# A change to a kernel

A Trainium2 kernel in raw Bass. Each change is traced through the code before it is run; then its result is given, and at the end why.

## The inputs

From the reference program:

~~~python
D_MODEL = 1024
BATCH = 1
SEQ = 256
DEPTH = 2
DEC_BATCH = 1
DEC_SEQ = 64
PAST_LEN = 128
CHUNK = 64
Q_BLOCK = 128
HEAD_DIM = 64
MIX_WIDTH = D_MODEL
H_MEM = 4
MEM_WIDTH = H_MEM * HEAD_DIM
SELF_WIDTH = MIX_WIDTH - MEM_WIDTH
H_A = SELF_WIDTH // (2 * HEAD_DIM)
H_B = SELF_WIDTH // HEAD_DIM
N_MEM = 256
N_BUCKETS = 32
REL_MAX_DIST = 128
D_FF = ((8 * D_MODEL // 3 + 127) // 128) * 128
N_A = DEPTH // 2
N_B = DEPTH - N_A
EPS = 1e-6
NEG_INF = -1e30
SCALE = HEAD_DIM ** -0.5
kernel_name = 'yoco_diff_fox_streaming_step'
~~~

The reference program's inputs, by name, type and shape:

~~~text
x_prompt: float32 [1, 256, 1024]
x_sample: float32 [1, 64, 1024]
mem_prompt: float32 [1, 256, 1024]
cache_a_k: float32 [1, 1, 128, 6, 2, 64]
cache_a_v: float32 [1, 1, 128, 6, 128]
cache_b_k: float32 [1, 128, 12, 64]
cache_b_v: float32 [1, 128, 12, 64]
cache_b_logf: float32 [1, 128, 12]
cache_mem_k: float32 [2, 1, 256, 4, 64]
cache_mem_v: float32 [2, 1, 256, 4, 64]
rel_table: float32 [32, 6]
g_ffn1: float32 [2, 1024]
w_ffn1_in: float32 [2, 1024, 5632]
w_ffn1_out: float32 [2, 2816, 1024]
g_attn: float32 [2, 1024]
g_ffn2: float32 [2, 1024]
w_ffn2_in: float32 [2, 1024, 5632]
w_ffn2_out: float32 [2, 2816, 1024]
w_out: float32 [2, 1024, 1024]
g_mem: float32 [2, 1024]
w_mkv: float32 [2, 1024, 512]
g_qm: float32 [2, 64]
g_km: float32 [2, 64]
w_in_a: float32 [1, 1024, 2560]
g_qa: float32 [1, 64]
g_ka: float32 [1, 64]
lam_q1: float32 [1, 64]
lam_k1: float32 [1, 64]
lam_q2: float32 [1, 64]
lam_k2: float32 [1, 64]
g_sub: float32 [1, 128]
w_in_b: float32 [1, 1024, 1024]
g_qb: float32 [1, 64]
g_kv: float32 [1024]
w_kv: float32 [1024, 1548]
b_f: float32 [12]
g_kb: float32 [64]
~~~

## The kernel

This version passes the check below. Parts that the changes do not touch are left out, as marked.

~~~python
import math
from contextlib import ExitStack
import concourse.bass as bass
import numpy as np
from concourse import mybir
F32 = mybir.dt.float32
F32R = mybir.dt.float32r
ALU = mybir.AluOpType
ACT = mybir.ActivationFunctionType
AX = mybir.AxisListType
P = 128
D = 1024
KD = D // P
D_FF = 2816
KF = D_FF // P
ROWS_P, ROWS_S, PAST, N_MEM = 256, 64, 128, 256
R = ROWS_P + ROWS_S
HD = 64
H_A, H_B, H_MEM = 6, 12, 4
# ... lines 20 to 47 left out
HNORM = {"mkv0": (0, 2, 0), "mkv1": (1, 2, 2), "pa_q": (2, 6, 4), "pa_k": (3, 8, 10), "sub": (4, 6, None),
# ... lines 49 to 61 left out
def offsets(sizes):
    at, table = 0, {}
    for name, n in sizes:
        table[name] = (at, n)
        at += n
    return table, at
# ... lines 68 to 71 left out
def attention_units(layer):
    units = []
    for t in range(6):
        if layer == 0:
            units.append(dict(kind="diff", tile=t, q=[t] * 5, segs=CHUNKED,
# ... lines 77 to 79 left out
        units.append(dict(kind="fox", tile=t, q=[t] * 5, segs=CHUNKED,
# ... lines 81 to 83 left out
    units.append(dict(kind="mem_s", tile=6, q=[6, 7], segs=[(4, 0, 0, 0, 256), (4, 1, 0, 512, 256)],
                      turn=[(0, 0, 0), (128, 1, 0), (512, 0, 128), (640, 1, 128)], turned=(256, 256)))
    for t in (6, 7):
        units.append(dict(kind="mem", tile=t, q=[t] * 4,
                          segs=[(c, c // 2, 256 * (c % 2), 256 * c, 256) for c in range(4)],
# ... lines 89 to 95 left out
EW = 1024
DEC = 832
DEC_HI = 640
def encoder_kernel(nc, a):
    ctx = ExitStack()
    with ctx:
        def sb(name, shape, dt=F32, where=ctx):
            return where.enter_context(nc.sbuf_tensor(name, shape, dt))
        def sem(name):
            return ctx.enter_context(nc.semaphore(name))
# ... lines 106 to 109 left out
        with ExitStack() as region:
            ew = sb("ew", [P, 3, EW], F32, region)
# ... lines 112 to 175 left out
        sm = sb("sm", [P, 2, 5])
        rc = sb("rc", [P, 2, 5])
        lf = sb("lf", [P, 3, H_B])
        lf8 = sb("lf8", [P, 4, H_B])
        lf8_hi = sb("lf8_hi", [P, 3 * H_B + P], F32R)
        lf8_lo = sb("lf8_lo", [P, 3 * H_B + P], F32R)
        zT = qk[0:H_B, 13, :]
        scratch = nc.dram_tensor("bias_scratch", [64, H_A, NREL + 1], F32, kind="Internal").ap()
        banks = [ctx.enter_context(nc.psum_tensor(f"bank{i}", [P, 512], F32)) for i in range(6)]
        aux = [banks[4], banks[5]]
        OB = ctx.enter_context(nc.psum_tensor("outs", [P, 1024], F32))
        MS, HS = OB[:, 0:512], OB[:, 512:1024]
        def part(array, offsets, name):
            o, n = offsets[name]
            return array[:, o:o + n]
        ident, gain, ones_d, epsc = (part(early, EARLY_AT, n) for n in ("ident", "gain", "ones_d", "eps"))
        selq, selo, spread = (part(select, SELECT_AT, n) for n in ("selq", "selo", "spread"))
        causal, zero, bfb, clf = (part(late, LATE_AT, n) for n in ("causal", "zero", "bf", "clf"))
        def out_tile_of(t):
            return qk[:, t if t < 6 else t + 6, :]
        def pair_of(column):
            return spread[:, column * P:(column + 1) * P]
        landed = [sem(f"landed{s}") for s in range(2)]
        hi_ready = [sem(f"hi_ready{s}") for s in range(2)]
        lo_ready = [sem(f"lo_ready{s}") for s in range(2)]
        half_used = sem("half_used")
        acc_ready = sem("acc_ready")
        acc_free = sem("acc_free")
        xn_hi = sem("xn_hi")
        xn_lo = sem("xn_lo")
        sq_ready = sem("sq_ready")
        ssum_step = sem("ssum_step")
        ms_ready = sem("ms_ready")
        root = sem("root")
        r_ready = sem("r_ready")
        hsq_ready = sem("hsq_ready")
        hsq_raw = sem("hsq_raw")
        hlo_ready = sem("hlo_ready")
        hstat = sem("hstat")
        hr_ready = sem("hr_ready")
        aux_ready = sem("aux_ready")
        aux_free = sem("aux_free")
        silu_out = sem("silu_out")
        hid_ready = sem("hid_ready")
        hh_ready = sem("hh_ready")
        hl_ready = sem("hl_ready")
        s_ready = sem("s_ready")
        s_taken = sem("s_taken")
# ... lines 224 to 229 stand in the diff
        av_done = sem("av_done")
        o_taken = sem("o_taken")
        mix_hi = sem("mix_hi")
        mix_lo = sem("mix_lo")
        sub_square = sem("sub_square")
        sub_stat = sem("sub_stat")
        sub_row = sem("sub_row")
        sub_scaled = sem("sub_scaled")
        sub_hi = sem("sub_hi")
        sub_lo = sem("sub_lo")
        zeroed = sem("zeroed")
        d_turns = sem("d_turns")
        dec_hi = sem("dec_hi")
        lf_step = sem("lf_step")
        lf_act = sem("lf_act")
        lf_ready = sem("lf_ready")
        wf_hi_ready = sem("wf_hi_ready")
        wf_lo_ready = sem("wf_lo_ready")
        lam_sum = sem("lam_sum")
        lam_exp = sem("lam_exp")
        trel_ready = sem("trel_ready")
        bias_in = sem("bias_in")
        dve_chain = sem("dve_chain")
        d_mem = [sem(f"d_mem{q}") for q in range(4)]
        d_piece = [sem(f"d_piece{q}") for q in range(3)]
        piece_hi = sem("piece_hi")
        piece_lo = sem("piece_lo")
        d_early = sem("d_early")
        d_x = sem("d_x")
        d_const = sem("d_const")
        d_cache_a = sem("d_cache_a")
        d_cache_b = sem("d_cache_b")
        d_scratch = sem("d_scratch")
        d_bias = sem("d_bias")
        d_out = sem("d_out")
        const_loads = [(select, a["select"]), (late, a["late"]), (hot, a["hot"]), (table, a["table"]),
                       (lamv, a["lamv"])]
        CONST = 16 * len(const_loads)
        weights = {"mkv0": a["w_mkv"][0:2], "mkv1": a["w_mkv"][2:4], "pa": a["w_in_a"], "pb": a["w_in_b"],
                   "kv": a["w_kv"], "wo0": a["w_out"][0:4], "wo1": a["w_out"][4:8],
                   "in0": a["w_ffn1_in"][0:22], "in1": a["w_ffn2_in"][0:22],
                   "in2": a["w_ffn1_in"][22:44], "in3": a["w_ffn2_in"][22:44],
                   "out0": a["w_ffn1_out"][0:16], "out1": a["w_ffn2_out"][0:16],
                   "out2": a["w_ffn1_out"][16:32], "out3": a["w_ffn2_out"][16:32]}
        block = ctx.enter_context(nc.Block())
        @block.sync
        def _(sp):
# ... lines 277 to 308 left out
            for layer in range(2):
                st = f"mkv{layer}"
                sp.wait_ge(aux_free, AUX0[st] + 4)
                store(a["o_mkT"][layer].rearrange("(k p) r -> p k r", p=P), kmT[:, layer])
                store(a["o_mv"][layer].rearrange("(k p) r -> p k r", p=P), vm[:, layer])
# ... lines 314 to 349 left out
        def _(pe):
            mm = nc.tensor.matmul
            def product(acc, slot, col, cols, ks, nk, mhi, mlo, start, stop, each=None):
                for q in range(nk):
# ... lines 354 to 359 left out
                    last = mm(acc, wl, mhi(ks[q]), start=False, stop=stop and q == nk - 1)
                return last
# ... lines 362 to 385 left out
            def head_broadcast(hn, f0, w, tiles=None):
                idx, s_n, _ = HNORM[hn]
# ... lines 388 to 392 left out
            def turn_values(f0, src, tiles, chunks):
                f = f0
                for lo, n in chunks:
                    for v0 in range(0, tiles, 4):
                        wait_aux(f)
                        for v in range(v0, min(v0 + 4, tiles)):
                            last = nc.tensor.transpose(aux[f % 2][0:n, (v - v0) * P:(v - v0 + 1) * P],
                                                       src[:, v, lo:lo + n], ident[:])
                        last.then_inc(aux_ready, 1)
                        f += 1
                return f
            def projection(stage, w, groups, tiles, xin=(xhi, xlo), norm_at=0, after=None):
                n0, t0, x0 = PAIR0[stage], TILE0[stage], XN0[stage]
                for j in range(tiles):
                    pair, slot, col = j // 4, (j // 2) % 2, j % 2
                    if col == 0 and not (j == 0 and stage == "mkv0"):
                        pe.wait_ge(lo_ready[slot], n0 + pair + 1)
# ... lines 410 to 426 left out
            def ffn_in(stage, stats=None, tail=None):
                n0, t0, x0 = PAIR0[stage], TILE0[stage], XN0[stage]
                def body(i, first, after=None):
                    for j in range(4):
                        slot, col = j // 2, j % 2
                        if col == 0:
                            pe.wait_ge(lo_ready[slot], n0 + i + 1)
# ... lines 434 to 456 left out
            def ffn_out(stage):
                n0, t0 = PAIR0[stage], TILE0[stage]
                h0 = {"out0": 0, "out1": KF, "out2": 2 * KF, "out3": 3 * KF}[stage]
                def body(i, first):
                    for q in range(2):
                        for slot in range(2):
                            pe.wait_ge(lo_ready[slot], n0 + 2 * i + q + 1)
                            if slot == 0:
                                wait_acc(t0 + 2 * i + q, 2)
                            each = None
                            if first and q == 0:
                                def each(k, slot=slot):
                                    pe.wait_ge(hl_ready, h0 + slot * (KF // 2) + k + 1)
                            last = product(banks[q][:, 0:R], slot, 0, P,
                                           range(slot * (KF // 2), KF), KF // 2,
                                           lambda k: hhi[:, k, :], lambda k: hlo[:, k, :],
                                           slot == 0, slot == 1, each)
                            last.then_inc(acc_ready if slot else half_used, 1)
                body(0, True)
                with pe.Fori(1, 4) as i:
                    body(i, False)
            def attention(layer, after_first=None):
                units, u0 = UNITS[layer], NU * layer
                def scores(i):
                    if i >= len(units):
                        return
                    unit, u = units[i], u0 + i
                    pair = banks[2 * (u % 2):2 * (u % 2) + 2]
                    last_of = {seg[1]: n for n, seg in enumerate(unit["segs"])}
                    for n, (c, b, at, _, keys) in enumerate(unit["segs"]):
                        first = n == 0 or unit["segs"][n - 1][1] != b
                        if first and u >= 2:
                            pe.wait_ge(s_taken, 2 * (u - 2) + b + 1)
                        qt, out = unit["q"][n], pair[b][:, at:at + keys]
                        stationary = qz[:, qt, c, :]
                        fox = unit["kind"] == "fox"
                        if fox and first:
                            lo, w = (0, 384) if b == 0 else (384, 448)
                            mm(pair[b][:, 0:w], pair_of(unit["tile"]), dec[:, lo:lo + w], start=True, stop=False)
                        t = unit["tile"]
                        if unit["kind"] == "mem":
                            last = mm(out, stationary, kmT[:, layer, t - 6, :], start=True, stop=True)
                        elif unit["kind"] == "mem_s":
                            last = mm(out, stationary, cmk[:, qt - 6, :], start=True, stop=True)
                        else:
                            k = kbT[:, t, :] if fox else qk[:, 6 + t, :]
                            if c < 4:
                                last = mm(out, stationary, k[:, 0:keys], start=not fox, stop=not fox or last_of[b] == n)
                            else:
                                mm(out[:, 0:PAST], stationary, ckT[:, t, :], start=not fox, stop=not fox)
                                last = mm(out[:, PAST:keys], stationary, k[:, ROWS_P:R], start=not fox, stop=True)
                        if last_of[b] == n:
# ... lines 509 to 524 stand in the diff
                        else:
                            last = nc.tensor.transpose(aux[b][:, to:to + P], ew[:, e, at:at + P], ident[:])
                    last.then_inc(pt_ready, 1)
                def values(i):
                    unit, u = units[i], u0 + i
                    t, w = unit["tile"], pt[:, u % 2, :]
                    pe.wait_ge(pt_first, u + 1)
                    pe.wait_ge(pt_second, u + 1)
                    if u >= 1:
                        pe.wait_ge(o_taken, u)
                    own = slice(t * P, (t + 1) * P)
                    if unit["kind"] == "mem_s":
                        for q in range(2):
                            for c in range(2):
                                last = mm(OB[:, q * P:(q + 1) * P], cmv[:, c, q * P:(q + 1) * P],
                                          w[:, 512 * c + q * P:512 * c + (q + 1) * P], start=c == 0, stop=c == 1)
                    elif unit["kind"] == "mem":
                        own = slice((t - 6) * P, (t - 5) * P)
                        mm(OB[:, 0:512], vm[:, layer, 0, own], w[:, 0:512], start=True, stop=False)
                        last = mm(OB[:, 0:512], vm[:, layer, 1, own], w[:, 512:1024], start=False, stop=True)
                    else:
                        q = HD if unit["kind"] == "diff" else P
                        mm(OB[:, 0:4 * q], vrow[:, 0, own], w[:, 0:4 * q], start=True, stop=False)
                        mm(OB[:, 2 * q:4 * q], vrow[:, 1, own], w[:, 4 * q:6 * q], start=False, stop=True)
                        mm(OB[:, 4 * q:5 * q], cv[:, own], w[:, 6 * q:7 * q], start=True, stop=False)
                        last = mm(OB[:, 4 * q:5 * q], vrow[:, 2, own], w[:, 7 * q:8 * q], start=False, stop=True)
                    last.then_inc(av_done, 1)
                def sub_stats(t):
                    if t == 0:
                        pe.wait_ge(hr_ready, HNORM["sub"][0])
                    pe.wait_ge(sub_square, t + 1)
                    mm(HS[:, 0:R], selo[:, 15 - t:143 - t].bitcast(F32), sqs[:, t, :], start=t == 0, stop=t == 5
                       ).then_inc(sub_stat, 1)
                def sub_rows(tiles):
                    for t in tiles:
                        if t == 0:
                            pe.wait_ge(hr_ready, HNORM["sub"][0] + 1)
                            pe.wait_ge(s_taken, 16)
                        if t == 2:
                            pe.wait_ge(s_taken, 18)
                        if t >= 4:
                            pe.wait_ge(sub_scaled, t - 3)
                        mm(banks[(2 + t) % 4][:, 0:R], spread[0:64, HD * t:HD * t + 1].broadcast_to([64, P]),
                           rs[:, 0:R], start=True, stop=True).then_inc(sub_row, 1)
                scores(0)
                scores(1)
                if after_first:
                    after_first()
                for i in range(len(units)):
                    turns_of(i)
                    scores(i + 2)
                    if layer == 0 and i == 8:
                        sub_rows((4, 5))
                    values(i)
                    if layer == 0 and 1 <= i <= 6:
                        sub_stats(i - 1)
                    if layer == 0 and i == 7:
                        sub_rows(range(4))
            def mix_out(stage, layer):
                n0, t0 = PAIR0[stage], TILE0[stage]
                def mixed(k):
                    if k >= 6:
                        pe.wait_ge(mix_lo, 9 * layer + k - 4)
                    elif layer == 0:
# ... lines 589 to 591 left out
                for j in range(8):
                    pair, slot, col = j // 4, (j // 2) % 2, j % 2
                    if col == 0:
                        pe.wait_ge(lo_ready[slot], n0 + pair + 1)
                    wait_acc(t0 + j)
                    if layer == 0 and j < 4:
                        pe.wait_ge(sub_scaled, 3 + j)
                    acc = banks[(t0 + j) % 4][:, 0:R]
                    for n, k in enumerate(range(KD)):
# ... lines 601 to 606 left out
                        last = mm(acc, wl, mixhi[:, k, :], start=False, stop=n == 7)
                    last.then_inc(acc_ready, 1)
# ... lines 609 to 623 left out
            def tail_mkv(layer, st):
                pe.wait_ge(bias_in, 1)
                pe.wait_ge(acc_free, TILE0[st] + 4)
                f = turn_values(AUX0[st], vT[:, 2 * layer:2 * layer + 2], 2, [(0, P), (P, P)])
# ... lines 628 to 648 left out
            for k in range(KD):
# ... lines 650 to 652 left out
                last = mm(acc, wl, xhi[:, k, :], start=False, stop=k == KD - 1)
            last.then_inc(aux_ready, 1)
            def tail_kv(j):
# ... lines 656 to 662 left out
                for c, lo in enumerate((0, 128, 192)):
                    last = nc.tensor.transpose(aux[f % 2][:, 16 * c:16 * c + H_B], zT[:, lo:lo + P],
                                               ident[0:H_B, 0:H_B])
                last.then_inc(aux_ready, 1)
# ... lines 667 to 669 left out
            def decays(j):
# ... lines 671 to 675 left out
                def add(out, chunk, at, w, first, last):
                    for n, lf_of in enumerate((lf8_hi, lf8_lo)):
                        done = mm(out, lf_of[:, chunk * H_B:chunk * H_B + P], turns[:, at:at + w],
                                  start=first and n == 0, stop=last and n == 1)
# ... lines 680 to 703 left out
        def _(act):
# ... lines 705 to 749 left out
            def projection(stage, w, groups, tiles, dst, roots_at, late_split=False, early_split=False,
                           after=None):
                n0, t0 = PAIR0[stage], TILE0[stage]
                nxt = block_size(NEXT[stage])
                if early_split:
                    split_hi(0, n0 + 1, nxt, acc_ready, t0 + 2)
                if stage in NORM:
                    row_norm(stage, w)
                for j in range(tiles):
                    pair, slot, col = j // 4, (j // 2) % 2, j % 2
                    if col == 1 and not (late_split and j == tiles - 1) and not (early_split and j == 1):
                        size = BLK if pair < tiles // 4 - 1 else nxt
                        split_hi(slot, n0 + pair + 1, size, acc_ready, t0 + j + 1)
# ... lines 763 to 770 left out
            def ffn_in(stage, after_first=None, tail=None):
                n0, t0 = PAIR0[stage], TILE0[stage]
# ... lines 773 to 776 left out
                def body(i, size):
                    for c in range(2):
                        act.wait_ge(acc_free, t0 + 4 * i + c + 1)
                        nc.scalar.activation(silu[:, c, :], gate[:, c, :], ACT.Silu).then_inc(silu_out, 1)
                        if c == 0:
                            split_hi(0, n0 + i + 1, BLK if size is None else size, acc_ready, t0 + 4 * i + 2)
                    for c in range(2):
                        if c == 1:
                            split_hi(1, n0 + i + 1, BLK if size is None else size, acc_ready, t0 + 4 * i + 4)
# ... lines 786 to 801 left out
            def ffn_out(stage, gname, xn):
                n0, t0 = PAIR0[stage], TILE0[stage]
                def body(i, size):
                    for q in range(2):
                        d = 2 * i + q
                        nsz = size if (size is not None and q == 1) else BLK_OUT
                        if nsz:
                            split_hi(0, n0 + d + 1, nsz, half_used, hu0[stage] + d + 1)
# ... lines 810 to 818 left out
                        if nsz:
                            split_hi(1, n0 + d + 1, nsz, acc_ready, t0 + d + 1)
# ... lines 821 to 823 left out
            def mix_out(stage, layer, gname, xn):
                n0, t0 = PAIR0[stage], TILE0[stage]
                for j in range(8):
# ... lines 827 to 830 left out
                    if col == 1:
                        split_hi(slot, n0 + pair + 1, BLK, acc_ready, t0 + j + 1)
            def attention(layer, after_first):
                units, u0 = UNITS[layer], NU * layer
                nc.scalar.preload_act_table_set("natural_log_exp_and_others")
                def exps(i, bank):
# ... lines 837 to 839 left out
                    act.wait_ge(s_taken, 2 * u + bank + 1)
                    for n, (_, b, _, at, keys) in enumerate(unit["segs"]):
                        if b == bank:
                            v = ew[:, u % 3, at:at + keys]
                            last = nc.scalar.activation(v, v, ACT.Exp, bias=nb[:, u % 2, n:n + 1], scale=-1.0,
                                                        accum_out=sm[:, u % 2, n:n + 1])
                    last.then_inc(exp_done, 1)
                def copy_first(i):
# ... lines 848 to 851 left out
                    w = 256 if unit["kind"] == "diff" else unit["turned"][0]
                    nc.scalar.activation(pt[:, u % 2, 0:w], aux[0][:, 0:w], ACT.Copy).then_inc(pt_first, 1)
                def out_hi(i):
# ... lines 855 to 857 left out
                    if unit["kind"] == "diff":
                        nc.scalar.activation(sqs[:, t, :], out_tile_of(t), ACT.Square).then_inc(sub_square, 1)
                    elif unit["kind"] == "mem_s":
                        nc.scalar.activation(mixhi[:, 6:8, ROWS_P:R], qk[:, 12:14, ROWS_P:R], ACT.Copy
                                             ).then_inc(mix_hi, 1)
                    else:
                        w = R if unit["kind"] == "fox" else ROWS_P
# ... lines 865 to 874 left out
                for i in range(len(units)):
                    if layer == 0 and i == 7:
                        head_root("sub", R)
                    exps(i + 1, 1)
                    if layer == 0 and i == 8:
# ... lines 880 to 884 left out
                if layer == 0:
# ... lines 886 to 940 left out
            def decays_hi(j):
# ... lines 942 to 944 left out
                for q, (lo, w) in enumerate(((0, 384), (384, 448))):
                    f = AUX0["dec"] + q
                    act.wait_ge(aux_ready, f + 1)
                    nc.scalar.activation(dec[0:H_B, lo:lo + w], aux[f % 2][0:H_B, 0:w], ACT.Copy
# ... lines 949 to 957 left out
        def _(dve):
            tt, stt, ts = nc.vector.tensor_tensor, nc.vector.scalar_tensor_tensor, nc.vector.tensor_scalar
            chain = [0]
            def link(ins):
                ins.then_inc(dve_chain, 1)
                chain[0] += 1
                dve.wait_ge(dve_chain, chain[0])
# ... lines 965 to 971 left out
            def newton(src, np_, w, tmp):
# ... lines 973 to 975 left out
                link(stt(out=t2_, in0=src, scalar=EPS, in1=t1_, op0=ALU.add, op1=ALU.mult))
                link(ts(t2_, t2_, -0.5, 1.5, ALU.mult, ALU.add))
                return t2_, t0_
            def row_norm(stage, w):
                v, t0_ = newton(MS[:, 0:w], P, w, (rt0, rt1, rt2))
                tt(r[:, 0:w], v, t0_, ALU.mult).then_inc(r_ready, 1)
                dve.wait_ge(r_ready, NORM[stage] + 1)
            def head_root(hn, w, tmp=(rt0, rt1, rt2)):
# ... lines 984 to 988 left out
                link(tt(val[0:64, 0:w], v, t0_, ALU.mult))
                link(nc.vector.tensor_copy(rs[:, 0:w], val[0:64, 0:w]))
                tt(rs[32:64, 0:w], val[32:64, 0:w], f32(rs[32:64, 0:w]), ALU.subtract).then_inc(hr_ready, 1)
            def head_scale(hn, f0, dst, g, w, tiles=None):
                for j in range(HNORM[hn][1]) if tiles is None else tiles:
                    dve.wait_ge(aux_ready, f0 + j + 1)
                    stt(out=dst(j), in0=dst(j), scalar=g(j), in1=aux[(f0 + j) % 2][:, 0:w],
                        op0=ALU.mult, op1=ALU.mult).then_inc(aux_free, 1)
            def query_blocks(src, t, g, scale):
                for e in range(2):
                    half = slice(HD * e, HD * e + HD)
                    last = stt(out=qz[half, t, :, HD * e:HD * e + HD],
                               in0=src[half, :].rearrange("p (c r) -> p c r", c=5), scalar=g[half, :],
                               in1=scale[half, 0:R].rearrange("p (c r) -> p c r", c=5), op0=ALU.mult, op1=ALU.mult)
                last.then_inc(aux_free, 1)
            def take_values(f0, tiles, chunks, dst):
                f = f0
                for c, (_, n) in enumerate(chunks):
# ... lines 1007 to 1013 left out
            def input_lo(src, at, k, w, lo=xlo, hi=xhi):
                stt(out=lo[:, k, 0:w], in0=src, scalar=gain[:, at:at + 1], in1=f32(hi[:, k, 0:w]),
                    op0=ALU.mult, op1=ALU.subtract).then_inc(xn_lo, 1)
            def inputs_lo(stage, gname, src, w, lo=xlo, hi=xhi, tiles=range(KD)):
                for k in tiles:
                    dve.wait_ge(xn_hi, XN0[stage] + k + 1)
                    input_lo(src(k), GAIN[gname] + k, k, w, lo, hi)
            def projection(stage, w, normed, tiles, dst, vdst, roots_at, late_split=False, after=None,
                           early_split=False):
                n0, t0 = PAIR0[stage], TILE0[stage]
                nxt = block_size(NEXT[stage])
                if early_split:
                    split_lo(0, n0 + 1, nxt)
                if stage in NORM:
                    row_norm(stage, w)
                for j in range(tiles):
                    pair, slot, col = j // 4, (j // 2) % 2, j % 2
                    dve.wait_ge(acc_ready, t0 + j + 1)
                    tt(dst(j) if j < normed else vdst(j - normed), banks[(t0 + j) % 4][:, 0:w], r[:, 0:w],
                       ALU.mult).then_inc(acc_free, 1)
                    if col == 1 and not (late_split and j == tiles - 1) and not (early_split and j == 1):
                        split_lo(slot, n0 + pair + 1, BLK if pair < tiles // 4 - 1 else nxt)
# ... lines 1036 to 1039 left out
            def ffn_in(stage, after_first=None, tail=None):
                n0, t0 = PAIR0[stage], TILE0[stage]
# ... lines 1042 to 1044 left out
                def body(i, size):
                    for c in range(2):
                        dve.wait_ge(acc_ready, t0 + 4 * i + c + 1)
                        tt(gate[:, c, :], banks[c][:, 0:R], r[:], ALU.mult).then_inc(acc_free, 1)
                    split_lo(0, n0 + i + 1, size)
                    for c in range(2):
                        dve.wait_ge(acc_ready, t0 + 4 * i + c + 3)
                        tt(up[:, c, :], banks[2 + c][:, 0:R], r[:], ALU.mult).then_inc(acc_free, 1)
                        dve.wait_ge(acc_free, t0 + 4 * i + c + 3)
                        dve.wait_ge(silu_out, m0 + 2 * i + c + 1)
                        tt(hid[:, c, :], up[:, c, :], silu[:, c, :], ALU.mult).then_inc(hid_ready, 1)
                        if c == 1:
                            split_lo(1, n0 + i + 1, size)
# ... lines 1058 to 1071 left out
            def ffn_out(stage, gname, xn):
                n0, t0 = PAIR0[stage], TILE0[stage]
                def body(i, size):
                    for q in range(2):
                        d = 2 * i + q
                        nsz = BLK_OUT if (size is None or q == 0) else size
                        if nsz:
                            split_lo(0, n0 + d + 1, nsz)
                        dve.wait_ge(acc_ready, t0 + d + 1)
                        xd = x[:, bass.ds(d, 1), :]
                        stt(out=xd, in0=banks[q][:, 0:R].unsqueeze(1), scalar=0.5, in1=xd,
                            op0=ALU.mult, op1=ALU.add).then_inc(acc_free, 1)
                        if xn:
                            dve.wait_ge(xn_hi, XN0[xn] + d + 1)
                            stt(out=xlo[:, bass.ds(d, 1), :], in0=xd, scalar=gain[:, bass.ds(GAIN[gname] + d, 1)],
                                in1=f32(xhi[:, bass.ds(d, 1), :]), op0=ALU.mult, op1=ALU.subtract
                                ).then_inc(xn_lo, 1)
                        if nsz:
                            split_lo(1, n0 + d + 1, nsz)
                with dve.Fori(0, 3) as i:
                    body(i, None)
                body(3, block_size(NEXT[stage]) if stage in NEXT else 0)
            def mix_out(stage, layer, gname, xn):
                n0, t0 = PAIR0[stage], TILE0[stage]
                for j in range(8):
                    pair, slot, col = j // 4, (j // 2) % 2, j % 2
                    dve.wait_ge(acc_ready, t0 + j + 1)
                    tt(x[:, j, :], banks[(t0 + j) % 4][:, 0:R], x[:, j, :], ALU.add).then_inc(acc_free, 1)
                    dve.wait_ge(xn_hi, XN0[xn] + j + 1)
                    input_lo(x[:, j, :], GAIN[gname] + j, j, R)
                    if col == 1:
                        split_lo(slot, n0 + pair + 1, BLK)
            def attention(layer, after_first):
                units, u0 = UNITS[layer], NU * layer
                def maxima(i, bank):
                    if i >= len(units):
                        return
                    unit, u = units[i], u0 + i
                    if bank == 0 and u >= 3:
                        dve.wait_ge(pt_ready, u - 2)
                    dve.wait_ge(s_ready, 2 * u + bank + 1)
                    for n, (c, b, at, to, keys) in enumerate(unit["segs"]):
                        if b != bank:
                            continue
                        low = 192 - 64 * (c if c < 4 else 2)
                        if unit["kind"] == "diff":
                            add = bias8[:, unit["tile"], low:low + keys]
                        elif unit["kind"] == "fox":
                            add = causal[:, low:low + keys]
                        else:
                            add = zero[:, 0:1].broadcast_to([P, keys])
                        last = nc.vector.tensor_tensor_reduce(
                            out=ew[:, u % 3, to:to + keys], in0=banks[2 * (u % 2) + b][:, at:at + keys], in1=add,
                            scale=-SCALE, scalar=-NEG, op0=ALU.add, op1=ALU.min, accum_out=nb[:, u % 2, n:n + 1])
                    last.then_inc(s_taken, 1)
                def invert(i, bank):
                    if i >= len(units):
                        return
                    unit, u = units[i], u0 + i
# ... lines 1131 to 1137 stand in the diff
                    if u >= 2:
                        dve.wait_ge(av_done, u - 1)
                    if unit["kind"] == "diff":
                        dst, src = pt[:, u % 2, 256:512], aux[1][:, 0:256]
                    else:
                        w = unit["turned"][1]
                        dst, src = pt[:, u % 2, 512:512 + w], aux[1][:, 0:w]
                    nc.vector.tensor_copy(dst, src).then_inc(pt_second, 1)
                def out_tile(i):
                    unit, u = units[i], u0 + i
                    t = unit["tile"]
                    dve.wait_ge(av_done, u + 1)
                    if unit["kind"] == "diff":
                        nc.vector.tensor_copy(out_tile_of(t), OB[:, 0:R]).then_inc(o_taken, 1)
                        return
                    for h in range(2):
                        half = slice(HD * h, HD * h + HD)
                        if unit["kind"] == "mem_s":
                            o = OB[half, 0:256].rearrange("p (c e r) -> p c e r", c=2, e=2)
                            dst = qk[half, 12:14, ROWS_P:R]
                        else:
                            n = 5 if unit["kind"] == "fox" else 4
                            o = OB[half, 0:n * P].rearrange("p (c e r) -> p c e r", c=n, e=2)
                            dst = out_tile_of(t)[half, 0:64 * n].rearrange("p (c r) -> p c r", c=n)
                        last = nc.vector.tensor_copy(dst, o[:, :, h])
                    last.then_inc(o_taken, 1)
                def sub_scale(tiles):
                    for t in tiles:
                        dve.wait_ge(sub_row, t + 1)
                        o = out_tile_of(t)
                        stt(out=o, in0=o, scalar=gsub[:, 0:1], in1=banks[(2 + t) % 4][:, 0:R],
                            op0=ALU.mult, op1=ALU.mult).then_inc(sub_scaled, 1)
                if layer == 0:
                    link(tt(idd[:], ident[:, 0:HD], ident[:, HD:P], ALU.add))
                    link(ts(idd[:], idd[:], lam[:, 1:2], None, ALU.mult))
                maxima(0, 0)
                maxima(0, 1)
                maxima(1, 0)
                after_first()
                invert(0, 0)
                maxima(1, 1)
                invert(0, 1)
                for i in range(len(units)):
                    copy_second(i)
                    invert(i + 1, 0)
                    maxima(i + 2, 0)
                    if layer == 0 and i == 7:
# ... lines 1185 to 1188 left out
                    if layer == 0 and i == 7:
                        sub_scale(range(3))
                    if layer == 0 and i == 8:
# ... lines 1192 to 1210 left out
            tt(lamt[:, 0, :], lamv[:, 0, :], lamv[:, 1, :], ALU.mult)
            link(tt(lamt[:, 1, :], lamv[:, 2, :], lamv[:, 3, :], ALU.mult))
            nc.vector.tensor_reduce(lam[:, 0:2], lamt[:], AX.X, ALU.add).then_inc(lam_sum, 1)
            dve.wait_ge(trel_ready, 1)
            ts(trel[:], banks[4][0:H_A, 0:NREL + 1], 1.0 / SCALE, None, ALU.mult).then_inc(bias_in, 1)
            inputs_lo("in0", "ffn1_0", lambda k: x[:, k, :], R)
            dve.wait_ge(lam_exp, 1)
            link(tt(lam[:, 0:1], lam[:, 3:4], lam[:, 2:3], ALU.subtract))
            link(nc.vector.memset(lam[0:64, 1:2], 1.0))
            link(ts(lam[64:128, 1:2], lam[64:128, 0:1], LAM_INIT, None, ALU.subtract))
            link(ts(gsub[:], gain[:, HGAIN["sub"]:HGAIN["sub"] + 1], 1.0 - LAM_INIT, None, ALU.mult))
            ts(lf8[:, 3, :], clf[:], 1.0 / SCALE, None, ALU.mult)
            projection("mkv1", N_MEM, 2, 4, lambda j: kmT[:, 1, j, :], lambda v: vT[:, 2 + v, 0:N_MEM], {1: "mkv0"})
            def tail_mkv(layer, st):
                take_values(AUX0[st], 2, [(0, P), (P, P)], lambda c: vm[:, layer, c, :])
                head_scale(st, AUX0[st] + 2, lambda j: kmT[:, layer, j, :], lambda j: hgain(f"km{layer}"), N_MEM)
# ... lines 1227 to 1256 left out
            tt(zT, aux[AUX0["kv"] % 2][0:H_B, 0:R], r[0:H_B, :], ALU.mult).then_inc(aux_free, 1)
            inputs_lo("in2", "ffn1_1", lambda k: x[:, k, :], R)
            def tail_kv():
                f = take_values(AUX0["kv"] + 1, 6, [(0, P), (P, P), (256, 64)], lambda c: vrow[:, c, :])
                dve.wait_ge(aux_ready, f + 1)
                for c in range(3):
                    last = tt(lz[:, c, :], aux[f % 2][:, 16 * c:16 * c + H_B], bfb[:], ALU.add)
                last.then_inc(aux_free, 1)
                dve.wait_ge(aux_free, f + 1)
                stt(out=lt[:, 0], in0=lz[:], scalar=-1.0, in1=lz[:], op0=ALU.mult, op1=ALU.max).then_inc(lf_step, 1)
                head_scale("kv", f + 1, lambda j: kbT[:, j, :], lambda j: hgain("kb"), R)
                dve.wait_ge(lf_act, 1)
                ts(lt[:, 2], lt[:, 1], 1.0, None, ALU.add).then_inc(lf_step, 1)
                dve.wait_ge(lf_step, 2)
                u, ln1, rec, poly = lt[:, 1], lt[:, 3], lt[:, 4], lt[:, 5]
                link(ts(rec, lt[:, 2], 1.0, 2.0 ** -23, ALU.subtract, ALU.max))
                link(nc.vector.reciprocal(rec, rec))
                link(ts(poly, u, 1 / 5, -1 / 4, ALU.mult, ALU.add))
                for c in (1 / 3, -1 / 2, 1.0):
                    link(tt(poly, poly, u, ALU.mult))
                    link(ts(poly, poly, c, None, ALU.add))
                link(stt(out=poly, in0=u, scalar=1 / 32, in1=poly, op0=ALU.is_lt, op1=ALU.mult))
                dve.wait_ge(lf_act, 2)
                link(tt(ln1, ln1, rec, ALU.mult))
                link(stt(out=ln1, in0=u, scalar=1 / 32, in1=ln1, op0=ALU.is_ge, op1=ALU.mult))
                link(tt(ln1, ln1, poly, ALU.add))
                link(tt(ln1, ln1, u, ALU.mult))
                link(stt(out=lf[:], in0=lz[:], scalar=0.0, in1=lt[:, 3], op0=ALU.min, op1=ALU.subtract))
                link(ts(lf8[:, 0:3, :], lf[:], 1.0 / SCALE, None, ALU.mult))
                link(nc.vector.memset(lf8[0:64, 2, :], 0.0))
                link(nc.vector.tensor_copy(lf8_hi[:, 0:4 * H_B], lf8[:].rearrange("p c h -> p (c h)")))
# ... lines 1288 to 1291 left out
            def decays_lo(j):
                if j != 5:
                    return
                for q, (lo, w) in enumerate(((0, 384), (384, 448))):
                    f = AUX0["dec"] + q
                    dve.wait_ge(dec_hi, q + 1)
                    tt(dec[32:32 + H_B, lo:lo + w], aux[f % 2][0:H_B, 0:w], f32(dec[0:H_B, lo:lo + w]), ALU.subtract
                       ).then_inc(aux_free, 1)
            projection("pb", R, 8, 8, lambda j: qk[:, j, :], None, {6: "pb_q"}, True, decays_lo)
            dve.wait_ge(zeroed, 3)
            for j in range(6):
                dve.wait_ge(aux_ready, AUX0["pb_q"] + j + 1)
                query_blocks(qk[:, j, :], j, hgain("qb"), aux[(AUX0["pb_q"] + j) % 2])
            def memory_queries():
                head_root("pb_m", R)
                for j in range(2):
                    dve.wait_ge(aux_ready, AUX0["pb_m"] + j + 1)
                    query_blocks(qk[:, 6 + j, :], 6 + j, hgain("qm1"), aux[(AUX0["pb_m"] + j) % 2])
                split_lo(1, PAIR0["wo1"], BLK)
            attention(1, memory_queries)
            mix_out("wo1", 1, "ffn2_1", "in3")
            ffn_in("in3")
            ffn_out("out3", None, None)
        @block.gpsimd
        def _(pool):
            def add_squares(g, w):
                for k in range(KD):
                    s = KD * g + k
                    pool.wait_ge(sq_ready, s + 1)
                    if k == 0:
                        if g >= 1:
                            pool.wait_ge(ms_ready, g)
                        nc.gpsimd.tensor_copy(ssum[:, 0:w], sq[:, 0, 0:w]).then_inc(ssum_step, 1)
                    else:
                        pool.wait_ge(ssum_step, s)
                        nc.gpsimd.tensor_tensor(ssum[:, 0:w], ssum[:, 0:w], sq[:, k % 2, 0:w], ALU.add
                                                ).then_inc(ssum_step, 1)
            def head_squares_lo(hn, src, w, written, count, tiles=None):
                for j in range(HNORM[hn][1]) if tiles is None else tiles:
                    s = HNORM[hn][2] + j
                    pool.wait_ge(written, count(j))
                    if s >= 1:
                        pool.wait_ge(hlo_ready, s)
                    nc.gpsimd.tensor_tensor(hsq[:, 0:w], src(j), src(j), ALU.mult).then_inc(hsq_raw, 1)
                    pool.wait_ge(hsq_raw, s + 1)
                    if s >= 2:
                        pool.wait_ge(hstat, s - 1)
                    pool.wait_ge(hsq_ready, s + 1)
                    nc.gpsimd.tensor_tensor(hsq_lo[:, s % 2, 0:w], hsq[:, 0:w],
                                            hsq_hi[:, s % 2, 0:w].bitcast(F32), ALU.subtract
# ... lines 1342 to 1348 stand in the diff
                    if i >= len(units):
                        return
# ... lines 1351 to 1359 stand in the diff
                                dg[:, u % 2, n0:n1], idd[:].unsqueeze(1).broadcast_to([P, n1 - n0, HD]),
                                rc[:, u % 2, n0:n1].unsqueeze(2).broadcast_to([P, n1 - n0, HD]), ALU.mult)
                        else:
                            for n in own:
# ... lines 1364 to 1370 stand in the diff
                    if unit["kind"] == "diff":
                        return
                    pool.wait_ge(mix_hi, 3 * layer + i - (6 if layer == 0 else 0) + 1)
                    if unit["kind"] == "mem_s":
                        nc.gpsimd.tensor_tensor(mixlo[:, 6:8, ROWS_P:R], qk[:, 12:14, ROWS_P:R],
                                                mixhi[:, 6:8, ROWS_P:R].bitcast(F32), ALU.subtract).then_inc(mix_lo, 1)
                    else:
                        w = R if unit["kind"] == "fox" else ROWS_P
                        nc.gpsimd.tensor_tensor(mixlo[:, t, 0:w], out_tile_of(t)[:, 0:w],
                                                mixhi[:, t, 0:w].bitcast(F32), ALU.subtract).then_inc(mix_lo, 1)
                def sub_tiles_lo(tiles):
                    for t in tiles:
                        pool.wait_ge(sub_hi, t + 1)
                        nc.gpsimd.tensor_tensor(mixlo[:, t, :], out_tile_of(t), mixhi[:, t, :].bitcast(F32),
                                                ALU.subtract).then_inc(sub_lo, 1)
                normalise(0)
                for i in range(len(units)):
                    normalise(i + 1)
                    if i >= 1:
                        out_lo(i - 1)
                if layer == 0:
                    sub_tiles_lo(range(6))
                out_lo(len(units) - 1)
            for dst, src in const_loads:
                pool.dma_start(dst[:], src).then_inc(d_const, 16)
            add_squares(0, N_MEM)
            head_squares_lo("mkv0", lambda j: kmT[:, 0, j, :], N_MEM, acc_free, lambda j: TILE0["mkv0"] + j + 1)
            pool.wait_ge(bias_in, 1)
            pool.dma_start(scratch.rearrange("p h x -> h p x"),
                           trel[:].unsqueeze(1).broadcast_to([H_A, 64, NREL + 1])).then_inc(d_scratch, 16)
            add_squares(1, R)
            head_squares_lo("mkv1", lambda j: kmT[:, 1, j, :], N_MEM, acc_free, lambda j: TILE0["mkv1"] + j + 1)
            pool.wait_ge(d_scratch, 16)
            row = H_A * (NREL + 1)
            shifted = bass.AP(scratch.tensor, 63, [[row - 1, 64], [NREL + 1, H_A], [1, 256]])
            for half in range(2):
                pool.dma_start(bias8[64 * half:64 * half + 64], shifted).then_inc(d_bias, 16)
            add_squares(2, R)
            pool.wait_ge(acc_ready, TILE0["pa"])
            nc.gpsimd.memset(qz[:], 0.0).then_inc(zeroed, 1)
            head_squares_lo("pa_q", lambda j: qk[:, j, :], R, acc_free, lambda j: TILE0["pa"] + j + 1)
            head_squares_lo("pa_k", lambda j: qk[:, 6 + j, :], R, acc_free, lambda j: TILE0["pa"] + 6 + j + 1)
            pool.wait_ge(acc_ready, TILE0["pa"] + 20)
            clear_pads()
            attention(0)
            add_squares(3, R)
            add_squares(4, R)
# ... lines 1418 to 1444 left out
def _constants():
# ... lines 1446 to 1450 left out
    def turn(first, middle, keys):
        j, k = first + p[:, None], np.arange(keys)[None, :]
# ... lines 1453 to 1512 left out
def kernel(**inputs):
# ... lines 1514 to 1517 left out
    aps = {k[3:]: nc.dram_tensor(k, v.shape, F32, kind="ExternalInput").ap() for k, v in arrays.items()}
    aps.update({k: nc.dram_tensor(k, s, F32, kind="ExternalOutput").ap() for k, s in OUTPUTS.items()})
# ... lines 1520 to 1535 left out
~~~

## The check

Each version is built for the chip and then run in the instruction-level simulator with its race detector on. The run must end, and the outputs must be finite and agree with the reference within bounds. A version can fail by a data race, a semaphore race, a deadlock, NaN or inf, wrong values, a read of memory that it has not written, or a refusal by the build. The simulator fills memory that was never written with NaN and refuses most reads of bytes that still belong to an earlier tile.

## Change 1, to the kernel above

~~~diff
--- before.py
+++ after.py
@@ -224,6 +224,9 @@
         exp_done = sem("exp_done")
         rc_ready = sem("rc_ready")
         w_ready = sem("w_ready")
+        w_first = sem("w_first")
+        pads_clear = sem("pads_clear")
+        w_second = sem("w_second")
         pt_ready = sem("pt_ready")
         pt_first = sem("pt_first")
         pt_second = sem("pt_second")
@@ -509,16 +512,23 @@
                             last.then_inc(s_ready, 1)
                 def turns_of(i):
                     unit, u = units[i], u0 + i
-                    e = u % 3
+                    e, whole = u % 3, u - 6
                     for n, (at, b, to) in enumerate(unit["turn"]):
                         half = len(unit["turn"]) // 2
                         if n == 0:
-                            pe.wait_ge(w_ready, 2 * u + 1)
+                            if unit["kind"] == "diff":
+                                pe.wait_ge(w_ready, 2 * u + 1)
+                            else:
+                                pe.wait_ge(w_first, whole + 1)
+                                pe.wait_ge(pads_clear, layer + 1)
                             if u >= 1:
                                 pe.wait_ge(pt_first, u)
                                 pe.wait_ge(pt_second, u)
                         if n == half:
-                            pe.wait_ge(w_ready, 2 * u + 2)
+                            if unit["kind"] == "diff":
+                                pe.wait_ge(w_ready, 2 * u + 2)
+                            else:
+                                pe.wait_ge(w_second, whole + 1)
                         if unit["kind"] == "diff":
                             last = mm(aux[to // 256][:, to % 256:to % 256 + HD], ew[:, e, at:at + P], dg[:, u % 2, b, :],
                                       start=True, stop=True)
@@ -1131,7 +1141,16 @@
                     own = [n for n, seg in enumerate(unit["segs"]) if seg[1] == bank]
                     n0, n1 = own[0], own[-1] + 1
                     dve.wait_ge(exp_done, 2 * u + bank + 1)
-                    nc.vector.reciprocal(rc[:, u % 2, n0:n1], sm[:, u % 2, n0:n1]).then_inc(rc_ready, 1)
+                    last = nc.vector.reciprocal(rc[:, u % 2, n0:n1], sm[:, u % 2, n0:n1])
+                    if unit["kind"] == "diff" or bank == 1:
+                        last.then_inc(rc_ready, 1)
+                        return
+                    link(last)
+                    for n in own:
+                        _, _, _, at, keys = unit["segs"][n]
+                        v = ew[:, u % 3, at:at + keys]
+                        last = ts(v, v, rc[:, u % 2, n:n + 1], None, ALU.mult)
+                    last.then_inc(w_first, 1)
                 def copy_second(i):
                     unit, u = units[i], u0 + i
                     dve.wait_ge(pt_ready, u + 1)
@@ -1342,7 +1361,8 @@
                                             ).then_inc(hlo_ready, 1)
             def clear_pads():
                 for lo in (64, 448, 960):
-                    nc.gpsimd.memset(ew[:, :, lo:lo + 64], 0.0)
+                    last = nc.gpsimd.memset(ew[:, :, lo:lo + 64], 0.0)
+                last.then_inc(pads_clear, 1)
             def attention(layer):
                 units, u0 = UNITS[layer], NU * layer
                 def normalise(i):
@@ -1351,9 +1371,9 @@
                     unit, u = units[i], u0 + i
                     if unit["kind"] == "diff" and u >= 2:
                         pool.wait_ge(pt_ready, u - 1)
-                    for bank in range(2):
+                    for bank in range(0 if unit["kind"] == "diff" else 1, 2):
                         own = [n for n, seg in enumerate(unit["segs"]) if seg[1] == bank]
-                        pool.wait_ge(rc_ready, 2 * u + bank + 1)
+                        pool.wait_ge(rc_ready, 2 * u + bank + 1 if u < 6 else u + 7)
                         if unit["kind"] == "diff":
                             n0, n1 = own[0], own[-1] + 1
                             last = nc.gpsimd.tensor_tensor(
@@ -1364,7 +1384,7 @@
                                 _, _, _, at, keys = unit["segs"][n]
                                 v = ew[:, u % 3, at:at + keys]
                                 last = nc.gpsimd.tensor_scalar(v, v, rc[:, u % 2, n:n + 1], None, ALU.mult)
-                        last.then_inc(w_ready, 1)
+                        last.then_inc(w_ready if unit["kind"] == "diff" else w_second, 1)
                 def out_lo(i):
                     unit, u = units[i], u0 + i
                     t = unit["tile"]
~~~

### Trace

1. The diff, hunk by hunk.
 - Semaphore hunk: adds `w_first`, `pads_clear`, `w_second`.
 - `turns_of` (TensorE): sets `whole = u - 6`. Units that are not diff wait on `w_first` at `whole + 1` and `pads_clear` at `layer + 1` before the first half, and on `w_second` at `whole + 1` before the second. Diff units keep `w_ready`.
 - `invert` (VectorE): for a non-diff unit with bank 0, the reciprocal goes through `link`, then `ts` scales the bank-0 segments of `ew[:, u % 3]` in place, and the last increments `w_first`. Otherwise `rc_ready` as before.
 - `clear_pads` (GpSimd): the last memset increments `pads_clear`.
 - `normalise` (GpSimd): non-diff units handle bank 1 only, wait `rc_ready` at `u + 7`, and increment `w_second`.

2. Unit numbering. Layer 0 gives six diff units, one mem_s and two mem, so u = 0..8; `mix_lo, 9 * layer` and `i == 8` agree. Layer 1 gives u = 9..17 with fox in place of diff. So diff is exactly u < 6, and `u - 6` numbers the other units 0..11.

3. Do the `rc_ready` counts agree? Diff units give two each: u=0 reaches 1 and 2, u=5 reaches 11 and 12. The waits `2 * u + bank + 1` are 11 and 12 at u=5. Then one increment per unit: u=6 reaches 13 and the wait is 6+7=13; u=9 reaches 16, wait 16; u=17 reaches 24, wait 24. VectorE alone increments it, in unit order. The counts match.

4. `w_first` and `w_second`. Each gets one increment per non-diff unit: u=6 is 1, u=8 is 3, u=9 is 4, u=17 is 12. The waits `whole + 1` are 1, 3, 4, 12. `w_first` comes only from VectorE and `w_second` only from GpSimd. `w_ready` ends at 12 and its last printed wait is `2 * 5 + 2` = 12. No wait is left asking for a count that has vanished.

5. Does the VectorE scaling read finished data? `dve.wait_ge(exp_done, 2 * u + bank + 1)` precedes it. Activations increment `exp_done` after the last segment of that bank, and the ScalarE queue is strict FIFO. So `ew` and the sums `sm` are written. The scale operand `rc[:, u % 2, n:n + 1]` comes from the instruction directly before, and the Trainium skill's VectorE page warns that a [P,1] statistic used as the next operation's scalar is read stale without a semaphore. `link(last)` attaches `dve_chain` to the reciprocal and waits for it before the first `ts`, which is the semaphore required.

6. Legality of the new operand form. `ts(v, v, rc..., None, ALU.mult)` is fp32 in SBUF with a per-partition SBUF scalar; the passing `ts(idd[:], idd[:], lam[:, 1:2], None, ALU.mult)` is the same form on this engine. Input and output coincide exactly rather than being shifted, so the partial overlap hazard of the two-port mode does not arise. All operands start at partition 0.

7. Does TensorE's first half read only what VectorE scaled? For mem_s, segments put bank 0 at `ew` 0:256 and bank 1 at 512:768. The turns are at 0, 128, 512, 640; `half` is 2, so turns 0 and 1 read bank 0, and 2 and 3 read bank 1. For mem, `256 * c` puts bank 0 in 0:512 and bank 1 in 512:1024. The turn lists of mem and fox are left out, but the old waits `2 * u + 1` and `2 * u + 2` already split the same list at the same `half`, bank 0 ahead of bank 1. The split is carried over.

8. Pads. The clears at 64, 448 and 960 are zeros that fox transposes read. Formerly GpSimd's bank-0 increment followed the memsets on its own queue and carried them; VectorE's `w_first` does not. Is the first fox unit, u=9, exposed? TensorE now waits `pads_clear` ≥ 2 there. Layer 0 calls `clear_pads()` once, before `attention(0)`. The call for layer 1 lies in lines 1418 to 1444, left out. The mem units of layer 0 overwrite the pads in every slot (u=7 fills all of slot 1, for instance), so the passing kernel has to clear them again before fox reads them, which gives the second increment. The increment sits on the third memset; each Q7 core takes instructions in turn and completion needs all eight, so the earlier two are finished as well.

9. Can the clear collide with VectorE's new writes? Fox keys are 64, 128, 192 and 256, 192 (bank widths 384 and 448), leaving 64-column gaps at exactly the three pads, so fox scaling does not touch them. Mem units do: u=15 writes slot 0. `maxima` for u=15 waits `pt_ready` ≥ 13, that is turns of u=12, which waited on `w_second` and `pads_clear` from GpSimd. That closes the write against the clear.

10. Slot reuse of `ew`. `maxima(u, 0)` waits `pt_ready, u - 2`, so turns of u-3 are done; those waited for both halves. For u=9 this is turns of u=6. VectorE and GpSimd scale disjoint columns of one slot: 0:512 against 512:1024.

11. Reuse of `rc`. `invert(u, ...)` writes column set u % 2, last read for u-2: by GpSimd, and for bank 0 of a non-diff unit by VectorE's `ts`. Within a layer it follows `copy_second(u - 1)`, which waits `pt_ready` ≥ u. That implies turns of u-1, hence the GpSimd increment for u-1 and, in queue order, its work for u-2; for a non-diff unit `w_first` for u-1 does the same for VectorE's `ts`. At u=9, `copy_second(8)` was passed in layer 0, so u=7 is closed too.

12. Could a cycle arise? `invert(i + 1, 0)` adds only a wait on its own chain. `turns_of` needs VectorE's bank 0, the pad clear and GpSimd's bank 1; GpSimd needs only the bank-1 reciprocal, which follows on VectorE without needing turns of the same unit. Turns of u=6 need `pads_clear` ≥ 1, met before `attention(0)` normalises anything. No loop is visible.

13. Other accesses on neighbours: `maxima(i + 2, 0)` after the new scaling writes another slot, since i+1 and i+2 differ modulo 3. Three more semaphores stay within the 256 on the core, of which some are reserved.

14. Forecast. No fault is found. The riskiest new access is TensorE reading the pads of a fox unit after a VectorE signal; `pe.wait_ge(pads_clear, layer + 1)` closes it, with the second call of the clear unprinted. The in-place scale by a fresh reciprocal is closed by `link(last)`. The version is expected to pass.

Verdict before the run: it passes the check (chance of passing: 90 in 100).

### Result

The version passed the check. It also gave the right result on a Trainium2 chip.

## Why change 1 passed

A near version failed with a data race:

~~~text
RaceCondition: Single-core race (core 0)
READ(ew) without proper synchronization with prior op WRITE(ew) which is Pool instruction #160, but this READ is only synchronized with Pool instructions through #159.
Prior Instruction I-9631 :  PL Memset wait:S[acc_ready]>=212 out=[dt.float32@ew_set+64:[[3072, 128], [1024, 3], [1, 64]]] mode=Const constant=0 
Current Instruction I-4950 :  PE Matmult wait:S[pt_second]>=9 out=[dt.float32@bank4_set:[[512, 128], [1, 128]]] in=[dt.float32@early_set+83:[[211, 128], [1, 128]], dt.float32@ew_set:[[3072, 128], [1, 128]]] start_tensor_calc=True stop_tensor_calc=True is_transpose=True tile_size=(128, 128) tile_position=(0, 0) 
~~~

From that version to this one:

~~~diff
--- before.py
+++ after.py
@@ -226,4 +226,5 @@
         w_ready = sem("w_ready")
         w_first = sem("w_first")
+        pads_clear = sem("pads_clear")
         w_second = sem("w_second")
         pt_ready = sem("pt_ready")
@@ -520,4 +521,5 @@
                             else:
                                 pe.wait_ge(w_first, whole + 1)
+                                pe.wait_ge(pads_clear, layer + 1)
                             if u >= 1:
                                 pe.wait_ge(pt_first, u)
@@ -1360,5 +1362,6 @@
             def clear_pads():
                 for lo in (64, 448, 960):
-                    nc.gpsimd.memset(ew[:, :, lo:lo + 64], 0.0)
+                    last = nc.gpsimd.memset(ew[:, :, lo:lo + 64], 0.0)
+                last.then_inc(pads_clear, 1)
             def attention(layer):
                 units, u0 = UNITS[layer], NU * layer
~~~

The most exposed access is TensorE's transpose of the first fox unit, u=9. It reads `ew[:, e, at:at + P]`, whose 128 columns include the pad at 64:128. VectorE's `w_first` covers the scaled segments but says nothing of GpSimd's memsets. In the kernel before the change, `w_ready` for bank 0 came from GpSimd, behind `clear_pads()` on the same queue, and so covered them.

The near version lacks `pads_clear`. Its message names the pair: Pool Memset I-9631 at `ew_set+64` against PE Matmult I-4950 reading 128 columns at `ew_set`, with `pt_second]>=9`, which is u=9 in slot 0. TensorE was ordered only through Pool #159, and the memset is #160.

Here `last.then_inc(pads_clear, 1)` and `pe.wait_ge(pads_clear, layer + 1)` supply the order: layer 1 waits for 2. The increment on the third memset suffices. The GPSIMD page of the Trainium skill states that each core starts the next instruction after its share of the last, and that an instruction completes only when all eight cores are done.

The rule that an access must be synchronised with an earlier write by another engine comes from the message. The second call of `clear_pads` is not printed; the memset's wait for `acc_ready` 212 and the pass make it likely.

The trace in hindsight. Step 8 decided it: it named u=9, the missing GpSimd order and the wait for 2.

One statement in step 8 is false: "The mem units of layer 0 overwrite the pads in every slot". Units 7 and 8 fill slots 1 and 2. Slot 0 gets mem_s, u=6, at 0:256 and 512:768, which covers the pad at 64 but not those at 448 and 960. The finding stands.

Steps 8 and 9 rested on left-out lines: the second clear and the column layout of the fox segments. The pass settles that `pads_clear` reaches 2, since TensorE would otherwise stop at u=9. Step 7 left the mem and fox turn lists unprinted; the clean run supports its split.

To carry over. When work moves from one engine to another and a wait moves with it, list every earlier write on the old engine's queue that the old increment also covered, such as zeroed pads, and check that the reader still waits for each.
